# A change to a kernel

A Trainium2 kernel in Tile for eight cores. Each change is traced through the code before it is run; then its result is given, and at the end why.

## The inputs

From the reference program:

~~~python
D_MODEL = 2048
BATCH = 1
SEQ = 256
DEPTH = 1
BRANCH_W = D_MODEL // 2
N_BRANCHES = 3
CONV_A_WIDTH = 31
ATT_PATTERNS = ((128, 1), (512, 4), (2048, 16))
ATT_GROUPS = len(ATT_PATTERNS)
ATT_HEADS = 8
ATT_HEAD_DIM = BRANCH_W // ATT_HEADS
ATT_W = ATT_GROUPS * ATT_HEADS * ATT_HEAD_DIM
ATT_BLOCK = 128
CONV_C_WIDTH = 3
OFF_Q = 2 * BRANCH_W
OFF_K = OFF_Q + ATT_W
OFF_V = OFF_K + ATT_W
OFF_C = OFF_V + ATT_W
OFF_G = OFF_C + 3 * BRANCH_W
N_IN = OFF_G + N_BRANCHES * D_MODEL
MOE_EXPERTS = 64
MOE_TOPK = 8
MOE_GROUPS = 8
MOE_TOPK_GROUPS = 4
MOE_FFN = D_MODEL // 8
MOE_SHARED_FFN = MOE_FFN
MOE_ROUTED_SCALE = 2.5
MOE_BLOCK = 128
LN_EPS = 1e-5
NEG_INF = -1e30
kernel_name = "hybrid_gated_conformer_dilated_shortconv_moe"
_drawn_inputs = setup_float32
def setup_float32(seed: int = 0) -> dict:
    key = jax.random.key(0)
    ks = jax.random.split(key, 21)
    L, D, F = DEPTH, D_MODEL, MOE_FFN
    beta = (8.0 * DEPTH) ** -0.25
    def nrm(k, shape, scale):
        return jax.random.normal(k, shape, jnp.float32) * scale
    return {
        "x": nrm(ks[0], (BATCH, SEQ, D), 1.0),
        "w_in": nrm(ks[1], (L, D, N_IN), D ** -0.5),
        "conv_a_w": nrm(ks[2], (L, CONV_A_WIDTH, BRANCH_W), CONV_A_WIDTH ** -0.5),
        "conv_a_b": nrm(ks[3], (L, BRANCH_W), 0.01),
        "ln_a_g": 1.0 + nrm(ks[4], (L, BRANCH_W), 0.01),
        "ln_a_b": nrm(ks[5], (L, BRANCH_W), 0.01),
        "conv_c_w": nrm(ks[6], (L, CONV_C_WIDTH, BRANCH_W), CONV_C_WIDTH ** -0.5),
        "w_branch": nrm(ks[7], (L, N_BRANCHES, BRANCH_W, D), BRANCH_W ** -0.5),
        "w_out": nrm(ks[8], (L, D, D), D ** -0.5 * beta),
        "ln1_g": 1.0 + nrm(ks[9], (L, D), 0.01),
        "ln1_b": nrm(ks[10], (L, D), 0.01),
        "router_w": nrm(ks[11], (L, D, MOE_EXPERTS), D ** -0.5),
        "router_bias": nrm(ks[12], (L, MOE_EXPERTS), 0.01),
        "w_gate": nrm(ks[13], (L, MOE_EXPERTS, D, F), D ** -0.5),
        "w_up": nrm(ks[14], (L, MOE_EXPERTS, D, F), D ** -0.5),
        "w_down": nrm(ks[15], (L, MOE_EXPERTS, F, D), F ** -0.5 * beta),
        "ws_gate": nrm(ks[16], (L, D, MOE_SHARED_FFN), D ** -0.5),
        "ws_up": nrm(ks[17], (L, D, MOE_SHARED_FFN), D ** -0.5),
        "ws_down": nrm(ks[18], (L, MOE_SHARED_FFN, D), MOE_SHARED_FFN ** -0.5 * beta),
        "ln2_g": 1.0 + nrm(ks[19], (L, D), 0.01),
        "ln2_b": nrm(ks[20], (L, D), 0.01),
    }
def setup_float32(seed=0):
    import zlib
    import numpy as np
    out = dict(_drawn_inputs(seed))
    spreads = {}
    factors = {'conv_a_b': 3.419, 'ln_a_g': 4.488, 'ln_a_b': 10.77, 'ln2_g': 33.893, 'ln2_b': 33.377}
    for name, (base, spread) in spreads.items():
        noise = np.random.default_rng([zlib.crc32(name.encode()), seed]).standard_normal(out[name].shape)
        drawn = base * np.exp(spread * noise) if base else spread * noise
        out[name] = __import__('jax').numpy.asarray(drawn.astype(out[name].dtype))
    for name, factor in factors.items():
        out[name] = (out[name] * factor).astype(out[name].dtype)
    return out
def setup_inputs():
    return {k: jnp.asarray(v).astype(jnp.bfloat16) for k, v in setup_float32(0).items()}
~~~

## The kernel

This version passes the check below. Lines that stand in the diff are not repeated here, as marked.

~~~python
import math
import ml_dtypes
import numpy as np
import concourse.bass as bass
import concourse.tile as tile
from concourse import mybir
BF = mybir.dt.bfloat16
F32 = mybir.dt.float32
I32 = mybir.dt.int32
ACT = mybir.ActivationFunctionType
ALU = mybir.AluOpType
AX = mybir.AxisListType
SH = ("core_a", "core_b", "hbm")
ALPHA = 2.0 ** 0.25
EPS = 1e-5
OFF_G = 14336
def input_shard_spec():
    return {
        "conv_a_w": (None, None, SH),
        "conv_a_b": (None, SH),
        "ln_a_g": (None, SH),
        "ln_a_b": (None, SH),
        "conv_c_w": (None, None, SH),
        "w_branch": (None, None, None, SH),
        "w_out": (None, SH, None),
        "w_gate": (None, SH, None, None),
        "w_up": (None, SH, None, None),
# ... lines 28 to 50 stand in the diff
    t = np.zeros((8, 4), np.int32)
    t[:, 0] = e0
    t[:, 1] = e1
    t[7, 2] = 1
    return t
def kernel(tc, ins, outs):
    nc = tc.nc
    out = outs[0]
    x = ins["x"][0]
    w_in = ins["w_in"][0]
    cbf_d = nc.inline_tensor(_const_bf(), name="cbf")
    cf_d = nc.inline_tensor(_const_f32(), name="cf32")
    tab_d = nc.inline_tensor(_tab(), name="tab")
    pid = nc.partition_id()
    blk0 = nc.sync.value_load(tab_d[bass.ds(pid, 1), 0:1], min_val=0, max_val=19)
    blk1 = nc.sync.value_load(tab_d[bass.ds(pid, 1), 1:2], min_val=0, max_val=19)
    is7 = nc.vector.value_load(tab_d[bass.ds(pid, 1), 2:3], min_val=0, max_val=1)
    from contextlib import ExitStack
# ... lines 69 to 77 stand in the diff
        X1 = cst.tile([128, 8, 2, 256], BF, name="X1")
# ... lines 79 to 85 stand in the diff
        MX = Z[:].rearrange("p a b -> p (a b)")
        xn = wk.tile([128, 2, 2048], BF, name="xn", tag="xn")
# ... lines 88 to 96 stand in the diff
        def wload(src, shape):
            t = ring.tile([128, 2048], BF, name="w", tag="w")
            v = t[:]
            if len(shape) == 2:
                v = v.rearrange("p (a b) -> p a b", b=shape[1])
            nc.sync.dma_start(out=v, in_=src)
            return v
        win_k = w_in.rearrange("(k p) c -> p k c", p=128)
        def win_piece(col):
            return [wload(win_k[:, 8 * h:8 * h + 8, bass.ds(col, 256)], (8, 256)) for h in range(2)]
        pieces = [win_piece(blk0 * 1024 + 256 * j) for j in range(4)]
        rows = cst.tile([37, 128], BF, name="rows")
        nc.scalar.dma_start(out=rows[0:31, :], in_=ins["conv_a_w"][0])
        nc.scalar.dma_start(out=rows[31:34, :], in_=ins["conv_c_w"][0])
# ... lines 111 to 131 stand in the diff
        nc.scalar.dma_start(out=rbias[:], in_=ins["router_bias"][:, :].broadcast_to([32, 64]))
        wsg = [wload(ins["ws_gate"][0].rearrange("(k p) f -> p k f", p=128)[:, 8 * h:8 * h + 8], (8, 256)) for h in range(2)]
        wsu = [wload(ins["ws_up"][0].rearrange("(k p) f -> p k f", p=128)[:, 8 * h:8 * h + 8], (8, 256)) for h in range(2)]
        wsd = [wload(ins["ws_down"][0, 128 * j:128 * j + 128, :], (2048,)) for j in range(2)]
        xT = wk.tile([128, 16, 256], BF, name="xT", tag="xT")
        for g in range(4):
            pt = ps([128, 4, 256], BF)
            for kk in range(4):
                for t in range(2):
                    k = 4 * g + kk
                    nc.tensor.transpose(pt[:, kk, 128 * t:128 * t + 128], xn[:, t, 128 * k:128 * k + 128], ident)
            (nc.vector.tensor_copy if g % 2 else nc.scalar.copy)(xT[:, 4 * g:4 * g + 4, :], pt[:])
        pp = ps([128, 64], BF)
        nc.tensor.transpose(pp[:, 0:37], rows[:, :], ident[0:37, 0:37])
# ... lines 146 to 152 stand in the diff
                                     start=(k == 0), stop=(k == 15))
# ... lines 154 to 160 stand in the diff
                inc = cc.remote_dma_broadcast_einops(dst, src, remote_sem=s, **kw)
                cc.wait_inc(s, inc, acquire=[dst])
            for j in range(8):
                p = proj_piece(pieces[j])
                for t in range(2):
                    T = 2 * j + t
                    d = (T % 2) * 8 + T // 2 - T
                    pos = T + is7 * d if d else T
                    nc.vector.tensor_copy(Z[:, bass.ds(pos, 1), :], p[:, t:t + 1, :])
# ... lines 170 to 196 stand in the diff
            nc.tensor.matmul(pm[:].rearrange("p a f -> p (a f)"), cf[0:8, 2, :], G8[:], start=True, stop=True)
            mu = wk.tile([128, 256], F32, name="mu")
            va = wk.tile([128, 256], F32, name="va")
            nc.vector.tensor_scalar(mu[:], pm[:, 0], 1.0 / 1024, None, ALU.mult)
            nc.vector.tensor_tensor(th[:], mu[:], mu[:], ALU.mult)
            nc.vector.scalar_tensor_tensor(va[:], pm[:, 1], 1.0 / 1024, th[:], ALU.mult, ALU.subtract)
            nc.vector.tensor_scalar(va[:], va[:], EPS, None, ALU.add)
            nc.scalar.activation(va[:], va[:], ACT.Sqrt)
            nc.vector.reciprocal(va[:], va[:])
            nc.vector.tensor_tensor(ca[:, 0], ca[:, 0], mu[:], ALU.subtract)
            nc.vector.tensor_tensor(ca[:, 0], ca[:, 0], va[:], ALU.mult)
            nc.vector.tensor_scalar(ca[:, 0], ca[:, 0], prm[:, 35:36], prm[:, 36:37], ALU.mult, ALU.add)
            nc.scalar.activation(ca[:, 1], ca[:, 0], ACT.Tanh, scale=0.5)
            nc.vector.tensor_scalar(ca[:, 1], ca[:, 1], 0.5, 0.5, ALU.mult, ALU.add)
# ... lines 211 to 217 stand in the diff
            nc.vector.tensor_scalar(cacc[:], cp[:, 0:256], prm[:, 31:32], None, ALU.mult)
            for tp in range(1, 3):
                nc.vector.scalar_tensor_tensor(cacc[:], cp[:, tp:tp + 256], prm[:, 31 + tp:32 + tp], cacc[:], ALU.mult, ALU.add)
            nc.vector.tensor_tensor(act[2][:], cacc[:], X0[:, 2, :], ALU.mult)
            bcast(AC[2][:], act[2][:], repeat="R p f -> S p R f")
            Q = [X0[:, 5, :], X1[:, 1, 1, :], X1[:, 4, 1, :]]
            K = [X0[:, 6, :], X1[:, 2, 1, :], X1[:, 5, 1, :]]
            V = [X1[:, 0, 1, :], X1[:, 3, 1, :], X1[:, 6, 1, :]]
            vt = wk.tile([128, 3, 2, 128], BF, name="vt")
            pv = ps([128, 3, 2, 128], BF)
            for g in range(3):
                for t in range(2):
                    nc.tensor.transpose(pv[:, g, t, :], V[g][:, 128 * t:128 * t + 128], ident)
            nc.vector.tensor_copy(vt[:], pv[:])
            scale = 128.0 ** -0.5
            pat = ps([128, 2, 128])
            for qt in range(2):
                nk = qt + 1
                sA = ps([128, 4, 128])
                sB = ps([128, 2, 128]) if qt else None
                blocks = []
                for g in range(3):
                    for kt in range(nk):
                        b = len(blocks)
                        o = sA[:, b, :] if b < 4 else sB[:, b - 4, :]
                        mask = cbf[:, 1 + g, :] if kt == qt else cbf[:, 4 + g, :]
                        nc.tensor.matmul(o, Q[g][:, 128 * qt:128 * qt + 128], K[g][:, 128 * kt:128 * kt + 128], start=True, stop=False)
                        nc.tensor.matmul(o, ident, mask, start=False, stop=True)
                        blocks.append((g, kt))
                nb = len(blocks)
                mx = wk.tile([128, 4], F32, name=f"mx{qt}")
                nA = min(nb, 4)
                nc.vector.tensor_reduce(mx[:, 0:1], sA[:, 0:nA, :], AX.XY, ALU.max)
                if qt:
# ... lines 252 to 258 stand in the diff
                    nc.vector.tensor_tensor(mx[:, 2:3], mx[:, 2:3], mx[:, 3:4], ALU.add)
                nc.vector.reciprocal(mx[:, 2:3], mx[:, 2:3])
                nc.vector.tensor_scalar(P[:, 0:nb], P[:, 0:nb], mx[:, 2:3], None, ALU.mult)
                pT = ps([128, 6, 128], BF)
                for b in range(nb):
                    nc.tensor.transpose(pT[:, b, :], P[:, b, :], ident)
                PT = wk.tile([128, 6, 128], BF, name=f"PT{qt}")
                nc.vector.tensor_copy(PT[:, 0:nb], pT[:, 0:nb])
                for b, (g, kt) in enumerate(blocks):
# ... lines 268 to 275 stand in the diff
                for dtl in range(2):
                    for r in range(8):
                        nc.tensor.matmul(p[:, dtl, :], wb[n][:, r, 128 * dtl:128 * dtl + 128], AC[n][:, r, :], start=(r == 0), stop=(r == 7))
                if idx == 0:
                    nc.vector.tensor_tensor(mg[:], p[:], G[:, n], ALU.mult)
                else:
                    nc.vector.tensor_tensor(mt[:], p[:], G[:, n], ALU.mult)
                    if idx == 1:
                        nc.vector.tensor_tensor(mg[:], mg[:], mt[:], ALU.add)
                    else:
                        for dtl in range(2):
                            r_ = lambda a: a.rearrange("p (s t i) -> p t s i", t=2, i=16)
                            nc.vector.tensor_tensor(
                                mT[:, dtl].rearrange("p t (s i) -> p t s i", i=16),
                                r_(mg[:, dtl]), r_(mt[:, dtl]), ALU.add)
            def out_chunk(dst, p, i):
                (nc.vector.tensor_copy if i % 2 else nc.scalar.copy)(dst, p)
            for t in range(2):
                for c in range(4):
# ... lines 295 to 307 stand in the diff
                nc.scalar.activation(sq[:], y[:], ACT.Square, accum_out=s2[:, 1:2])
                pstat = ps([128, 2])
                nc.tensor.matmul(pstat[:], blkones, s2[:], start=True, stop=True)
                m3 = wk.tile([128, 4], F32, name="m3", tag="m3")
                nc.vector.tensor_copy(m3[:, 0:2], pstat[:])
                nc.vector.tensor_tensor(m3[:, 2:3], m3[:, 0:1], m3[:, 0:1], ALU.mult)
                nc.vector.tensor_tensor(m3[:, 1:2], m3[:, 1:2], m3[:, 2:3], ALU.subtract)
                nc.vector.tensor_scalar(m3[:, 1:2], m3[:, 1:2], EPS, None, ALU.add)
                nc.vector.memset(m3[:, 2:3], -0.5)
                nc.gpsimd.tensor_tensor(m3[:, 3:4], m3[:, 1:2], m3[:, 2:3], ALU.pow)
                nc.vector.tensor_scalar(y[:], y[:], m3[:, 0:1], m3[:, 3:4], ALU.subtract, ALU.mult)
                nc.vector.tensor_tensor(y[:], y[:], lnp[:, gi, :], ALU.mult)
                if dst_b is not None:
                    nc.vector.tensor_tensor(dst_b, y[:], lnp[:, gi + 1, :], ALU.add)
                if dst is not None:
                    nc.vector.tensor_tensor(dst, y[:], lnp[:, gi + 1, :], ALU.add)
            hf = cst.tile([128, 512], F32, name="hf")
            hb = cst.tile([128, 512], BF, name="hb")
# ... lines 326 to 343 stand in the diff
                    k = 4 * q + j
                    nc.tensor.matmul(plg[0:32, :], hTf[:, j, q, :], rw[:, k, :], start=(k == 0), stop=(k == 15))
            R = lambda shape, nm: wk.tile(shape, F32, name=nm)
            sc = R([32, 64], "sc")
            nc.scalar.activation(sc[:], plg[0:32, :], ACT.Tanh, scale=0.5)
            nc.vector.tensor_scalar(sc[:], sc[:], 0.5, 0.5, ALU.mult, ALU.add)
            ch = R([32, 64], "ch")
            nc.vector.tensor_tensor(ch[:], sc[:], rbias[:], ALU.add)
            g8 = R([32, 8, 8], "g8")
            for g in range(8):
                nc.vector.max(g8[:, g, :], ch[:, 8 * g:8 * g + 8])
            SENT = -1e30
            gs = R([32, 16], "gs")
            nc.vector.memset(gs[:], SENT)
            nc.vector.tensor_tensor(gs[:, 0:8], g8[:, :, 0], g8[:, :, 1], ALU.add)
            t8 = R([32, 8], "t8")
            nc.vector.max(t8[:], gs[:, 0:8])
            nc.vector.memset(t8[:, 4:8], SENT)
            gr = R([32, 16], "gr")
            nc.vector.match_replace(gr[:], t8[:], gs[:], -3e38)
            gm = R([32, 8], "gm")
            nc.vector.tensor_tensor(gm[:], gr[:, 0:8], gs[:, 0:8], ALU.is_equal)
            cm = R([32, 64], "cm")
            nc.vector.scalar_tensor_tensor(cm[:].rearrange("p (g e) -> p g e", g=8), gm[:].unsqueeze(2).broadcast_to([32, 8, 8]), SENT,
                                           ch[:].rearrange("p (g e) -> p g e", g=8), ALU.mult, ALU.add)
            e8 = R([32, 8], "e8")
            nc.vector.max(e8[:], cm[:])
            cr = R([32, 64], "cr")
            nc.vector.match_replace(cr[:], e8[:], cm[:], -3e38)
            nc.vector.tensor_tensor(cr[:], cr[:], cm[:], ALU.not_equal)
            wt = R([32, 64], "wt")
            ws = R([32, 1], "wsum")
            nc.vector.scalar_tensor_tensor(wt[:], cr[:], 1.0, sc[:], ALU.mult, ALU.mult, accum_out=ws[:])
            nc.vector.reciprocal(ws[:], ws[:])
            nc.vector.tensor_scalar(wt[:], wt[:], ws[:, 0:1], 2.5, ALU.mult, ALU.mult)
            bcast(W2[:], wt[:], rearrange="R (t i) (S e) -> S (R i) t e", sizes=dict(t=2, e=8))
            pg = ps([128, 4, 32])
            for o, ww in ((0, wsg), (2, wsu)):
                for ft in range(2):
                    for q in range(4):
                        for j in range(4):
                            k = 4 * q + j
                            nc.tensor.matmul(pg[:, o + ft, :], ww[k // 8][:, k % 8, 128 * ft:128 * ft + 128], hTb[:, j, q, :],
                                             start=(k == 0), stop=(k == 15))
            sg = R([128, 2, 32], "sg")
            nc.scalar.activation(sg[:], pg[:, 0:2], ACT.Tanh, scale=0.5)
# ... lines 390 to 450 stand in the diff
~~~

## The check

Each version is built for the chip and then run in the instruction-level simulator with its race detector on. The run must end, and the outputs must be finite and agree with the reference within bounds. A version can fail by a data race, a semaphore race, a deadlock, NaN or inf, wrong values, a read of memory that it has not written, or a refusal by the build. The simulator fills memory that was never written with NaN and refuses most reads of bytes that still belong to an earlier tile. Tile gives a tile its slot at its first write; tiles of one tag take their slots in the order in which the code first writes them, while other ready work may be reordered; a deadlock over slots is found when the kernel is built.

## Change 1, to the kernel above

~~~diff
--- before.py
+++ after.py
@@ -28,23 +28,27 @@
         "w_down": (None, SH, None, None),
     }
 def _const_bf():
-    c = np.zeros((128, 7, 128), np.float32)
+    c = np.zeros((128, 12, 128), np.float32)
     c[:, 0] = np.eye(128)
+    c[:, 8] = np.triu(np.ones((128, 128)), 1) + 512 * np.eye(128)
+    c[:, 9] = 1.0
+    c[:, 10:12] = np.arange(256).reshape(1, 2, 128)
     q = np.arange(128)[:, None]
     k = np.arange(128)[None, :]
     for g, dil in enumerate((1, 4, 16)):
         same = (q - k) % dil == 0
         c[:, 1 + g] = np.where((k <= q) & same, 0.0, -1e30)
         c[:, 4 + g] = np.where(same & ((k >= q) if g == 0 else True), 0.0, -1e30)
-    return c.reshape(128, 896).astype(ml_dtypes.bfloat16)
+    return c.reshape(128, 1536).astype(ml_dtypes.bfloat16)
 def _const_f32():
-    c = np.zeros((128, 3, 128), np.float32)
+    c = np.zeros((128, 4, 128), np.float32)
     c[:, 0] = np.eye(128)
     p = np.arange(128)
-    t, i = p // 64, p % 16
-    c[:, 1] = ((t[:, None] == t[None, :]) & (i[:, None] == i[None, :])) / 2048.0
+    c[:, 1] = (p[:, None] % 32 == p[None, :] % 32) / 2048.0
+    c[:, 3, 0] = 512 + p
+    c[:, 3, 1] = 640 + p
     c[:, 2] = 1.0
-    return c.reshape(128, 384)
+    return c.reshape(128, 512)
 def _tab():
     e0 = [0, 1, 11, 12, 13, 2, 5, 18]
     e1 = [8, 3, 6, 9, 4, 7, 10, 19]
@@ -69,9 +73,11 @@
     with ExitStack() as es:
         pool = lambda name, bufs, **kw: es.enter_context(tc.tile_pool(name=name, bufs=bufs, **kw))
         cst = pool("cst", 1)
-        ring = pool("ring", 17)
+        ring = pool("ring", 20)
         wk = pool("wk", 1)
-        psum = pool("ps", 8, space=bass.MemoryType.PSUM)
+        psum = pool("ps", 4, space=bass.MemoryType.PSUM)
+        def gu(shape, dt=F32):
+            return psum.tile(shape, dt, name="gu", tag="gu", bufs=2)
         def ps(shape, dt=F32, **kw):
             return psum.tile(shape, dt, name="ps", tag="ps", **kw)
         X0 = cst.tile([128, 8, 256], BF, name="X0")
@@ -79,7 +85,7 @@
         G8 = cst.tile([8, 512], F32, name="G8")
         AC = [cst.tile([128, 8, 256], BF, name=f"AC{n}") for n in range(3)]
         RS = cst.tile([128, 8, 512], BF, name="RS")
-        HA = cst.tile([128, 2, 2048], BF, name="HA")
+        HA = cst.tile([128, 4, 2, 512], BF, name="HA")
         W2 = cst.tile([128, 2, 8], F32, name="W2")
         Z = cst.tile([128, 16, 256], BF, name="Z")
         nc.gpsimd.memset(Z[:], 0.0)
@@ -88,9 +94,9 @@
         xr = x.rearrange("(t p) d -> p t d", p=128)
         for q in range(4):
             nc.sync.dma_start(out=xn[:, :, q * 512:(q + 1) * 512], in_=xr[:, :, q * 512:(q + 1) * 512])
-        cbf = cst.tile([128, 7, 128], BF, name="cbf")
-        nc.scalar.dma_start(out=cbf[:], in_=cbf_d[:, :].rearrange("p (a b) -> p a b", a=7))
-        cf = cst.tile([128, 3, 128], F32, name="cf")
+        cbf = cst.tile([128, 12, 128], BF, name="cbf")
+        nc.scalar.dma_start(out=cbf[:], in_=cbf_d[:, :].rearrange("p (a b) -> p a b", a=12))
+        cf = cst.tile([128, 4, 128], F32, name="cf")
         ident = cbf[:, 0, :]
         identf = cf[:, 0, :]
         blkones = cf[:, 1, :]
@@ -111,21 +117,17 @@
         nc.scalar.dma_start(out=rows[34:35, :], in_=ins["conv_a_b"][:, :])
         nc.scalar.dma_start(out=rows[35:36, :], in_=ins["ln_a_g"][:, :])
         nc.scalar.dma_start(out=rows[36:37, :], in_=ins["ln_a_b"][:, :])
-        nc.scalar.dma_start(out=cf[:], in_=cf_d[:, :].rearrange("p (a b) -> p a b", a=3))
+        nc.scalar.dma_start(out=cf[:], in_=cf_d[:, :].rearrange("p (a b) -> p a b", a=4))
         pieces += [win_piece(blk1 * 1024 + 256 * j) for j in range(4)]
         gpieces = [win_piece(pid * 256 + OFF_G + 2048 * n) for n in range(2)]
         wb = [wload(ins["w_branch"][0, n].rearrange("(r p) d -> p r d", p=128), (8, 256)) for n in range(3)]
         wo = [wload(ins["w_out"][0, 128 * j:128 * j + 128, :], (2048,)) for j in range(2)]
         lnp = cst.tile([128, 4, 512], BF, name="lnp")
         for j, nm in enumerate(("ln1_g", "ln1_b", "ln2_g", "ln2_b")):
-            v = ins[nm][0].rearrange("(q o c) -> q o c", q=4, o=1).broadcast_to([4, 16, 512])
-            for t in range(2):
-                nc.scalar.dma_start(out=lnp[64 * t:64 * t + 64, j, :], in_=v)
+            nc.scalar.dma_start(out=lnp[:, j, :],
+                                in_=ins[nm][0].rearrange("(q o c) -> q o c", q=4, o=1).broadcast_to([4, 32, 512]))
         xs = cst.tile([128, 512], BF, name="xs")
-        for t in range(2):
-            nc.scalar.dma_start(
-                out=xs[64 * t:64 * t + 64, :],
-                in_=x[bass.ds(pid * 32 + 16 * t, 16), :].rearrange("i (q c) -> q i c", q=4))
+        nc.scalar.dma_start(out=xs[:], in_=x[bass.ds(pid * 32, 32), :].rearrange("i (q c) -> q i c", q=4))
         rwb = cst.tile([128, 16, 64], BF, name="rwb")
         nc.scalar.dma_start(out=rwb[:], in_=ins["router_w"][0].rearrange("(k p) e -> p k e", p=128))
         rbias = cst.tile([32, 64], BF, name="rbias")
@@ -146,7 +148,7 @@
         prm = cst.tile([128, 37], F32, name="prm")
         nc.vector.tensor_copy(prm[:], pp[:, 0:37])
         def proj_piece(pc):
-            p = ps([128, 2, 256])
+            p = gu([128, 4, 256])
             for t in range(2):
                 for k in range(16):
                     nc.tensor.matmul(p[:, t, :], pc[k // 8][:, k % 8, 128 * t:128 * t + 128], xT[:, k, :],
@@ -154,7 +156,7 @@
             return p
         groups = [list(range(8))]
         shared = [X0, X1, G8, *AC, RS, HA, W2]
-        with tc.collective(replica_groups=groups, shared_outs=[s[:] for s in shared], sems=11) as cc:
+        with tc.collective(replica_groups=groups, shared_outs=[s[:] for s in shared], sems=14) as cc:
             sems = list(cc.sems)
             def bcast(dst, src, **kw):
                 s = sems.pop()
@@ -170,27 +172,27 @@
                 if j == 3:
                     bcast(X0[:], Z[:, 0:8, :], rearrange="R p S f -> S p R f")
             bcast(X1[:], Z[:], rearrange="R p (b S) f -> S p R b f")
-            G = wk.tile([128, 3, 2, 256], BF, name="G")
+            G = wk.tile([128, 3, 2, 256], F32, name="G", tag="G")
             for n in range(2):
                 p = proj_piece(gpieces[n])
-                nc.scalar.activation(G[:, n], p[:], ACT.Tanh, scale=0.5)
+                nc.scalar.activation(G[:, n], p[:, 0:2], ACT.Tanh, scale=0.5)
             nc.scalar.activation(G[:, 2], X1[:, 7], ACT.Tanh, scale=0.5)
             for n in range(3):
                 nc.vector.tensor_scalar(G[:, n], G[:, n], 0.5, 0.5, ALU.mult, ALU.add)
             th = wk.tile([128, 256], F32, name="th")
             nc.scalar.activation(th[:], X0[:, 1, :], ACT.Tanh, scale=0.5)
             nc.vector.tensor_scalar(th[:], th[:], 0.5, 0.5, ALU.mult, ALU.add)
-            ap_ = wk.tile([128, 286], BF, name="apad")
+            ap_ = wk.tile([128, 286], F32, name="apad")
             nc.vector.memset(ap_[:, 0:30], 0.0)
             nc.vector.tensor_tensor(ap_[:, 30:286], th[:], X0[:, 0, :], ALU.mult)
-            ca = wk.tile([128, 2, 256], F32, name="ca")
+            ca = wk.tile([128, 2, 256], F32, name="ca", tag="ca")
             nc.vector.tensor_scalar(ca[:, 0], ap_[:, 0:256], prm[:, 0:1], prm[:, 34:35], ALU.mult, ALU.add)
             for tp in range(1, 31):
                 nc.vector.scalar_tensor_tensor(ca[:, 0], ap_[:, tp:tp + 256], prm[:, tp:tp + 1], ca[:, 0], ALU.mult, ALU.add)
             nc.vector.tensor_tensor(ca[:, 1], ca[:, 0], ca[:, 0], ALU.mult)
             pst = ps([128, 512])
             nc.tensor.matmul(pst[0:1, :], cf[:, 2, 0:1], ca[:].rearrange("p a f -> p (a f)"), start=True, stop=True)
-            st1 = wk.tile([1, 512], F32, name="st1")
+            st1 = wk.tile([1, 512], F32, name="st1", tag="st1")
             nc.scalar.copy(st1[:], pst[0:1, :])
             bcast(G8[:], st1[:], repeat="R p f -> S (R p) f")
             pm = ps([128, 2, 256])
@@ -211,7 +213,7 @@
             act = [wk.tile([128, 256], BF, name=f"act{n}") for n in range(3)]
             nc.vector.tensor_tensor(act[0][:], ca[:, 0], ca[:, 1], ALU.mult)
             bcast(AC[0][:], act[0][:], repeat="R p f -> S p R f")
-            cp = wk.tile([128, 258], BF, name="cp")
+            cp = wk.tile([128, 258], F32, name="cp")
             nc.vector.memset(cp[:, 0:2], 0.0)
             nc.vector.tensor_tensor(cp[:, 2:258], X0[:, 3, :], X0[:, 4, :], ALU.mult)
             cacc = wk.tile([128, 256], F32, name="cacc")
@@ -252,7 +254,7 @@
                     nc.vector.tensor_reduce(mx[:, 1:2], sB[:], AX.XY, ALU.max)
                     nc.vector.tensor_tensor(mx[:, 0:1], mx[:, 0:1], mx[:, 1:2], ALU.max)
                 nc.vector.tensor_scalar(mx[:, 0:1], mx[:, 0:1], -scale, None, ALU.mult)
-                P = wk.tile([128, 6, 128], BF, name=f"P{qt}")
+                P = wk.tile([128, 6, 128], BF, name=f"P{qt}", tag=f"P{qt}")
                 nc.scalar.activation(P[:, 0:nA], sA[:, 0:nA, :], ACT.Exp, bias=mx[:, 0:1], scale=scale, accum_out=mx[:, 2:3])
                 if qt:
                     nc.scalar.activation(P[:, 4:6], sB[:], ACT.Exp, bias=mx[:, 0:1], scale=scale, accum_out=mx[:, 3:4])
@@ -268,8 +270,8 @@
                     nc.tensor.matmul(pat[:, qt, :], vt[:, g, kt, :], PT[:, b, :], start=(b == 0), stop=(b == nb - 1))
                 nc.scalar.copy(act[1][:, 128 * qt:128 * qt + 128], pat[:, qt, :])
             bcast(AC[1][:], act[1][:], repeat="R p f -> S p R f")
-            mg = wk.tile([128, 2, 256], F32, name="mg")
-            mt = wk.tile([128, 2, 256], F32, name="mt")
+            mg = wk.tile([128, 2, 256], F32, name="mg", tag="mg")
+            mt = wk.tile([128, 2, 256], F32, name="mt", tag="mt")
             mT = wk.tile([128, 2, 2, 128], BF, name="mT")
             for idx, n in enumerate((0, 2, 1)):
                 p = ps([128, 2, 256])
@@ -295,13 +297,13 @@
                     p = ps([128, 512])
                     for dtl in range(2):
                         nc.tensor.matmul(p[:], mT[:, dtl, t, :], wo[dtl][:, 512 * c:512 * c + 512], start=(dtl == 0), stop=(dtl == 1))
-                    out_chunk(MX[:, 512 * (4 * t + c):512 * (4 * t + c + 1)], p[:], c)
+                    out_chunk(MX[:, 512 * (2 * c + t):512 * (2 * c + t + 1)], p[:], c)
             pat_rs = "R (S i) (m c) -> S (m i) R c"
             bcast(RS[:], MX, rearrange=pat_rs, sizes=dict(i=16, c=512))
             def layer_norm(rs, base, base_scale, gi, dst, dst_b, pacc, start):
                 for r in range(8):
                     nc.tensor.matmul(pacc[:], ident, rs[:, r, :], start=(start and r == 0), stop=(r == 7))
-                y = wk.tile([128, 512], F32, name="y", tag="y")
+                y = wk.tile([128, 512], F32, name="y", tag="st1")
                 sq = wk.tile([128, 512], F32, name="sq", tag="sq")
                 s2 = wk.tile([128, 2], F32, name="s2", tag="s2")
                 nc.vector.scalar_tensor_tensor(y[:], base, base_scale, pacc[:], ALU.mult, ALU.add, accum_out=s2[:, 0:1])
@@ -326,18 +328,18 @@
             pa = ps([128, 512])
             layer_norm(RS, xs[:], ALPHA, 0, hf[:], hb[:], pa, True)
             pat_ag = "R (m i) c -> S (R i) (m c)"
-            bcast(HA[:].rearrange("p t c -> p (t c)"), hb[:], repeat=pat_ag, sizes=dict(i=16))
-            rw = wk.tile([128, 16, 64], F32, name="rw")
+            bcast(HA[:].rearrange("p q t c -> p (q t c)"), hb[:], repeat=pat_ag, sizes=dict(i=16))
+            rw = wk.tile([128, 16, 64], F32, name="rw", tag="G")
             nc.scalar.copy(rw[:], rwb[:])
             pht = ps([128, 4, 128])
             for j in range(4):
                 nc.tensor.transpose(pht[:, j, :], hf[:, 128 * j:128 * j + 128], identf)
-            hTf = wk.tile([128, 4, 4, 32], F32, name="hTf")
+            hTf = wk.tile([128, 4, 4, 32], F32, name="hTf", tag="mg")
             hTb = wk.tile([128, 4, 4, 32], BF, name="hTb")
             for j in range(4):
-                v = pht[:, j, :].rearrange("p (t q i) -> p q t i", t=2, q=4)
-                nc.vector.tensor_copy(hTf[:, j].rearrange("p q (t i) -> p q t i", t=2), v)
-                nc.scalar.copy(hTb[:, j].rearrange("p q (t i) -> p q t i", t=2), v)
+                v = pht[:, j, :].rearrange("p (q i) -> p q i", q=4)
+                nc.vector.tensor_copy(hTf[:, j], v)
+                nc.scalar.copy(hTb[:, j], v)
             plg = ps([128, 64])
             for q in range(4):
                 for j in range(4):
@@ -390,61 +392,146 @@
             nc.vector.scalar_tensor_tensor(sg[:], sg[:], 1.0, pg[:, 0:2], ALU.add, ALU.mult)
             sa = wk.tile([128, 2, 32], BF, name="sa")
             nc.vector.scalar_tensor_tensor(sa[:], sg[:], 0.5, pg[:, 2:4], ALU.mult, ALU.mult)
-            apd = wk.tile([128, 2, 4, 2, 4, 16], BF, name="apd")
+            apd = wk.tile([128, 2, 4, 4, 32], BF, name="apd", tag="mt")
             nc.gpsimd.memset(apd[:], 0.0)
             for q in range(4):
                 for f in range(2):
-                    nc.vector.tensor_copy(apd[:, f, q, :, q, :], sa[:, f].rearrange("p (t i) -> p t i", t=2))
+                    nc.vector.tensor_copy(apd[:, f, q, q, :], sa[:, f])
             shp = psum.tile([128, 512], F32, name="shp", tag="ps")
             for q in range(4):
                 for f in range(2):
-                    nc.tensor.matmul(shp[:], apd[:, f, q].rearrange("p t a i -> p (t a i)"), wsd[f][:, 512 * q:512 * q + 512],
+                    nc.tensor.matmul(shp[:], apd[:, f, q].rearrange("p a i -> p (a i)"), wsd[f][:, 512 * q:512 * q + 512],
                                      start=(q == 0 and f == 0), stop=(q == 3 and f == 1))
-            shs = wk.tile([128, 512], F32, name="shs")
+            shs = wk.tile([128, 512], F32, name="shs", tag="P0")
             nc.vector.scalar_tensor_tensor(shs[:], hf[:], ALPHA, shp[:], ALU.mult, ALU.add)
-            hT = wk.tile([128, 16, 256], BF, name="hT", tag="xn")
-            for g in range(4):
-                pt = ps([128, 4, 256], BF)
-                for kk in range(4):
-                    for t in range(2):
-                        k = 4 * g + kk
-                        nc.tensor.transpose(pt[:, kk, 128 * t:128 * t + 128], HA[:, t, 128 * k:128 * k + 128], ident)
-                (nc.vector.tensor_copy if g % 2 else nc.scalar.copy)(hT[:, 4 * g:4 * g + 4, :], pt[:])
-            acc = [wk.tile([128, 2048], F32, name=f"acc{t}", tag="acc1" if t else "xT") for t in range(2)]
+            kr = lambda nm, e: ins[nm][0, e].rearrange("(k p) f -> p k f", p=128)
+            wg, wu = [], []
             for e in range(8):
-                kr = lambda nm: ins[nm][0, e].rearrange("(k p) f -> p k f", p=128)
-                wg = [wload(kr("w_gate")[:, 8 * h:8 * h + 8], (8, 256)) for h in range(2)]
-                wu = [wload(kr("w_up")[:, 8 * h:8 * h + 8], (8, 256)) for h in range(2)]
-                wd = [wload(ins["w_down"][0, e, 128 * j:128 * j + 128, :], (2048,)) for j in range(2)]
-                pgu = []
-                for ww in (wg, wu):
-                    p = ps([128, 2, 256])
+                wg.append([wload(kr("w_gate", e)[:, 8 * h:8 * h + 8], (8, 256)) for h in range(2)])
+                wu.append([wload(kr("w_up", e)[:, 8 * h:8 * h + 8], (8, 256)) for h in range(2)])
+            wd = [[wload(ins["w_down"][0, 2 * g:2 * g + 2, :, 512 * q:512 * q + 512].rearrange("e (f p) d -> p (e f) d", p=128), (4, 512))
+                   for g in range(4)] for q in range(4)]
+            tri_ones = cbf[:, 8:10, :].rearrange("p a b -> p (a b)")
+            zero_tri = cbf[:, 7:9, :].rearrange("p a b -> p (a b)")
+            ones = cbf[:, 9, :]
+            tri = cbf[:, 8, :]
+            iota = cbf[:, 10:12, :].rearrange("p a b -> p (a b)")
+            selb = wk.tile([128, 2, 8], BF, name="selb")
+            nc.vector.tensor_scalar(selb[:], W2[:], 0.0, None, ALU.is_gt)
+            ppos = ps([128, 3, 8])
+            nc.tensor.matmul(ppos[:, 2, :], ones, selb[:, 0, :], start=True, stop=False)
+            nc.tensor.matmul(ppos[:, 2, :], ones, selb[:, 1, :], start=False, stop=True)
+            nc.tensor.matmul(ppos[:, 0, :], tri, selb[:, 0, :], start=True, stop=True)
+            nc.tensor.matmul(ppos[:, 1, :], ones, selb[:, 0, :], start=True, stop=False)
+            nc.tensor.matmul(ppos[:, 1, :], tri, selb[:, 1, :], start=False, stop=True)
+            cnt = wk.tile([1, 8], I32, name="cnt")
+            nc.vector.tensor_scalar(cnt[:], ppos[0:1, 2, :], 1.0, None, ALU.max)
+            posm = wk.tile([128, 2, 8], F32, name="posm")
+            nc.vector.tensor_scalar(posm[:], ppos[:, 0:2, :], -512.0, None, ALU.add)
+            w2h = wk.tile([128, 2, 8], BF, name="w2h")
+            w2l = wk.tile([128, 2, 8], BF, name="w2l")
+            nc.vector.tensor_copy(w2h[:], W2[:])
+            nc.vector.tensor_tensor(w2l[:], W2[:], w2h[:], ALU.subtract)
+            engs = {"pe": nc.tensor, "act": nc.scalar, "dve": nc.vector}
+            shp1, shp2 = {}, {}
+            for e in range(8):
+                for nm, eng in engs.items():
+                    n = eng.value_load(cnt[0:1, e:e + 1], min_val=1, max_val=256)
+                    if nm == "pe":
+                        shp1[nm, e] = eng.shape_register(e)
+                        eng.move_shape([shp1[nm, e]], [[(1, n)]])
+                    else:
+                        shp2[nm, e] = eng.shape_register(e)
+                        eng.move_shape([shp2[nm, e]], [[(1, n), (256, 2)]])
+            SelT = Z[:].rearrange("p (e s) f -> p e s f", s=2)
+            AS = X1
+            gub = [gu([128, 4, 256]) for _ in range(2)]
+            for g_ in gub:
+                nc.vector.memset(g_[:], 0.0)
+            XT, SEL, AT, WS = {}, {}, {}, {}
+            def stage_a(e):
+                sel = SEL[e] = wk.tile([128, 2, 256], BF, name="sel", tag="sel", bufs=4)
+                for t in range(2):
+                    nc.vector.tensor_scalar(sel[:, t, :], iota, posm[:, t, e:e + 1], None, ALU.is_equal)
+                if e % 2 == 0:
+                    pb = ps([128, 2, 256])
+                    for j in range(2):
+                        nc.tensor.matmul(pb[:, j, :], selb[:, 0, e + j:e + j + 1].broadcast_to([128, 128]), tri_ones, start=True, stop=False)
+                        nc.tensor.matmul(pb[:, j, :], selb[:, 1, e + j:e + j + 1].broadcast_to([128, 128]), zero_tri, start=False, stop=True)
+                    for sb in range(2):
+                        nc.vector.tensor_scalar(SelT[:, e:e + 2, sb, :], pb[:], cf[:, 3, sb:sb + 1], None, ALU.is_equal)
+                xt = XT[e] = wk.tile([128, 16, 256], BF, name="xt", tag="xT" if e % 2 else "xn")
+                sr = shp1["pe", e]
+                for kk in range(8):
+                    pg_ = ps([128, 2, 256])
+                    for j in range(2):
+                        k = 2 * kk + j
+                        for t in range(2):
+                            nc.tensor.matmul(pg_[:, j, :].shape_from_register(sr), HA[:, k // 4, t, 128 * (k % 4):128 * (k % 4) + 128],
+                                             sel[:, t, :].shape_from_register(sr), start=(t == 0), stop=(t == 1))
+                    if kk % 2:
+                        q_ = shp2["dve", e]
+                        nc.vector.tensor_copy(xt[:, 2 * kk:2 * kk + 2, :].shape_from_register(q_), pg_[:].shape_from_register(q_))
+                    else:
+                        q_ = shp2["act", e]
+                        nc.scalar.activation(xt[:, 2 * kk:2 * kk + 2, :].shape_from_register(q_), pg_[:].shape_from_register(q_), ACT.Copy)
+            def stage_b(e):
+                g_ = gub[e % 2]
+                xt = XT[e]
+                sr = shp1["pe", e]
+                for o, ww in ((0, wg[e]), (2, wu[e])):
                     for ft in range(2):
                         for k in range(16):
-                            nc.tensor.matmul(p[:, ft, :], ww[k // 8][:, k % 8, 128 * ft:128 * ft + 128], hT[:, k, :], start=(k == 0), stop=(k == 15))
-                    pgu.append(p)
-                eg = wk.tile([128, 2, 256], F32, name="eg", tag="eg")
-                nc.scalar.activation(eg[:], pgu[0][:], ACT.Tanh, scale=0.5)
-                nc.vector.scalar_tensor_tensor(eg[:], eg[:], 1.0, pgu[0][:], ALU.add, ALU.mult)
-                ea = wk.tile([128, 2, 256], BF, name="ea", tag="ea", bufs=2)
-                nc.vector.scalar_tensor_tensor(ea[:], eg[:], 0.5, pgu[1][:], ALU.mult, ALU.mult)
-                for t in range(2):
-                    for c in range(4):
+                            nc.tensor.matmul(g_[:, o + ft, :].shape_from_register(sr), ww[k // 8][:, k % 8, 128 * ft:128 * ft + 128],
+                                             xt[:, k, :].shape_from_register(sr), start=(k == 0), stop=(k == 15))
+                eg = wk.tile([128, 2, 256], F32, name="eg", tag="ca")
+                nc.scalar.activation(eg[:], g_[:, 0:2], ACT.Tanh, scale=0.5)
+                nc.vector.scalar_tensor_tensor(eg[:], eg[:], 1.0, g_[:, 0:2], ALU.add, ALU.mult)
+                ea = AT[e] = wk.tile([128, 2, 256], BF, name="ea", tag="ea", bufs=2)
+                nc.vector.scalar_tensor_tensor(ea[:], eg[:], 0.5, g_[:, 2:4], ALU.mult, ALU.mult)
+            def stage_c(e):
+                ea = AT[e]
+                pw = ps([128, 2])
+                for sb in range(2):
+                    for m, (t, w_) in enumerate(((0, w2h), (1, w2h), (0, w2l), (1, w2l))):
+                        nc.tensor.matmul(pw[:, sb:sb + 1], SEL[e][:, t, 128 * sb:128 * sb + 128], w_[:, t, e:e + 1], start=(m == 0), stop=(m == 3))
+                wsl = wk.tile([128, 2], F32, name="wsl", tag="wsl", bufs=2)
+                nc.vector.tensor_copy(wsl[:], pw[:])
+                pt = ps([128, 2, 256], BF)
+                for sb in range(2):
+                    for f in range(2):
+                        nc.tensor.transpose(pt[:, sb, 128 * f:128 * f + 128], ea[:, f, 128 * sb:128 * sb + 128], ident)
+                asl = wk.tile([128, 2, 256], BF, name="asl", tag="asl", bufs=2)
+                for sb in range(2):
+                    nc.scalar.activation(asl[:, sb, :], pt[:, sb, :], ACT.Copy, scale=wsl[:, sb:sb + 1])
+                pas = ps([128, 2, 256])
+                for f in range(2):
+                    for sb in range(2):
+                        nc.tensor.matmul(pas[:, f, :], asl[:, sb, 128 * f:128 * f + 128], SelT[:, e, sb, :], start=(sb == 0), stop=(sb == 1))
+                nc.vector.tensor_copy(AS[:, e], pas[:])
+            ET = mybir.EngineType
+            with tc.manual_schedule(engines={ET.PE}):
+                stage_a(0)
+                stage_a(1)
+                for e in range(8):
+                    stage_b(e)
+                    if e + 2 < 8:
+                        stage_a(e + 2)
+                    if e >= 1:
+                        stage_c(e - 1)
+                stage_c(7)
+                for q in range(4):
+                    for t in range(2):
                         p = ps([128, 512])
-                        for f in range(2):
-                            nc.tensor.matmul(p[:], ea[:, f, 128 * t:128 * t + 128], wd[f][:, 512 * c:512 * c + 512], start=(f == 0), stop=(f == 1))
-                        a = acc[t][:, 512 * c:512 * c + 512]
-                        if e == 0:
-                            nc.vector.tensor_scalar(a, p[:], W2[:, t, e:e + 1], None, ALU.mult)
-                        elif e < 7:
-                            nc.vector.scalar_tensor_tensor(a, p[:], W2[:, t, e:e + 1], a, ALU.mult, ALU.add)
-                        else:
-                            nc.vector.scalar_tensor_tensor(MX[:, 512 * (4 * t + c):512 * (4 * t + c + 1)], p[:], W2[:, t, e:e + 1], a, ALU.mult, ALU.add)
-            bcast(RS[:], MX, rearrange=pat_rs, sizes=dict(i=16, c=512))
+                        for m in range(16):
+                            nc.tensor.matmul(p[:], AS[:, m // 2, m % 2, 128 * t:128 * t + 128], wd[q][m // 4][:, m % 4, :], start=(m == 0), stop=(m == 15))
+                        out_chunk(MX[:, 512 * (2 * q + t):512 * (2 * q + t + 1)], p[:], t)
+            for q in range(4):
+                bcast(RS[32 * q:32 * q + 32], MX[:, 1024 * q:1024 * q + 1024], rearrange="R (S i) (t c) -> S (t i) R c", sizes=dict(i=16, c=512))
             pb = ps([128, 512])
             ob = wk.tile([128, 512], BF, name="ob")
             layer_norm(RS, shs[:], 1.0, 2, None, ob[:], pb, True)
-            bcast(HA[:].rearrange("p t c -> p (t c)"), ob[:], repeat=pat_ag, sizes=dict(i=16))
-        orow = out[0].rearrange("(r t i) d -> t r i d", t=2, i=16)
+            bcast(HA[:].rearrange("p q t c -> p (q t c)"), ob[:], repeat=pat_ag, sizes=dict(i=16))
+        orow = out[0].rearrange("(r t i) (q c) -> t r i q c", t=2, i=16, q=4)
         for t in range(2):
-            nc.sync.dma_start(out=orow[t], in_=HA[:, t, :])
+            nc.sync.dma_start(out=orow[t], in_=HA[:, :, t, :])
~~~

### Trace

1. Hunks in order.
- Constants: `cbf` 7→12 planes, `cf` 3→4, `blkones` now `p % 32`.
- Pools: ring 17→20; PSUM `ps` 8→4 plus new tag `gu`, bufs=2. `HA` becomes [128,4,2,512].
- `lnp` and `xs` loads are re-laid as (q, 32 rows).
- `proj_piece` uses `gu`; sems 11→14; `G`, `apad` and `cp` become F32.
- Tags are shared: `G`/`rw`, `ca`/`eg`, `st1`/`y`, `mg`/`hTf`, `mt`/`apd`, `P0`/`shs`, `xn` and `xT`/`xt`.
- MX chunk order is 2c+t; `hTf`, `hTb` and `apd` are re-laid.
- The dense expert loop becomes gather, FFN and scatter with shape registers; RS goes out in four broadcasts; the output store changes.

2. Layout. `mT` uses "(s t i)", so token = 32s+16t+i sits in tile t, partition 16s+i. Chunk m = 2c+t lands at receiver partition 16m+i = 32c+16t+i. `xs` "i (q c) -> q i c" puts token offset 16t+i, quarter q at 32q+16t+i, which agrees. `lnp` repeats quarter q over 32 rows. `blkones` must join the four quarters of one token; those share p % 32, which is what it tests.

3. `HA`: "R (m i) c -> S (R i) (m c)" gives partition 16R+i and free (q t c), since m = 2q+t. Stage_a reads `HA[:, k // 4, t, ...]` at column 128*(k % 4): k=5 is quarter 1, column 128, hence feature 640 = 128*5. The store's `HA[:, :, t, :]` goes to (r, i, q, c), in agreement. `pht` columns are 32q+i, so "p (q i)" is right, and k = 4q+j matches. `apd[:, f, q, q, :]` gives stationary column 32q+i, matching `hf` rows.

4. Semaphores popped: X0, X1, G8, AC0, AC2, AC1, RS, HA, W2 is 9; four RS quarters make 13; the last HA makes 14. The pool is 14. Each quarter uses `MX[:, 1024*q:...]`, chunks 2q and 2q+1, into RS rows 32q..32q+31; all four are waited on through `acquire=[dst]` before the second layer norm.

5. PSUM banks. `gu` [128,4,256] F32 is 4096 B, two banks, times two is 4 banks; `ps` 4 × 1 bank; total 8, which the Trainium skill's PSUM page gives as the whole. Could four `ps` slots deadlock in attention? `pat` gets its slot after `pT` of qt=0. At qt=1 the live tiles are `pat`, `sA`, `sB`, then `pT`: four, and `sA` is freed by its Exp. No fifth tile is needed to release any of them.

6. SBUF total, padded to 32 B.
- cst: 4096+8192+2048+12288+8192+8192+64+8192+3072+2048+256+4096+1024+2048+128+160+2048+1024 = 67168.
- Ring: 20×4096 = 81920; sum 149088.
- wk: xn and xT 16384, G 6144, th 1024, apad 1152, ca 2048, st1 2048, mu/va 2048, act 1536, cp 1056, cacc 1024, vt 1536, mx 64, P0 2048, P1 1536, PT 3072, mg 2048, mt 2048, mT 1024, sq 2048, s2/m3 64, hTb 1024 = 50976. Router and `sg`/`sa` add 2176; selb..w2l 192; sel 4096; ea 2048; wsl 64; asl 2048; ob 1024. Sum 62624.
- Total 211712 against about 212,800. It fits with about 1,100 B to spare.

7. Positions. Plane 8 is strict upper ones plus 512 on the diagonal. `ppos[:, 0]` for token m is the count of earlier selected tokens, plus 512 if m is selected. After −512, selected tokens hold 0..n−1 and the others are negative, so `is_equal` with iota 0..255 (exact in bf16) selects correctly. For t=1, `ones` adds the first tile's total. The `SelT` path adds `tri_ones` and `zero_tri` (plane 7 is zero) and compares with 512+slot; an unselected token holds at most 256. Each `ppos` group finishes before the next `start=True`, so cleared bits lose nothing.

8. Partial widths. `cnt` is max(count,1), so n≥1. `pg_` is written over n columns and evacuated with (1,n),(256,2), the row step of both `pg_` and `xt`. Stage_b reads n columns of `xt`. Then `g_[:, 0:2]` is read over all 256 columns: are the tails unwritten? `nc.vector.memset(g_[:], 0.0)` wrote both `gub` tiles, and they are not reallocated. Later tails hold expert e−2's finite values. `start=True` clears bits, not data. In stage_c, `wsl` for slots ≥ n is a sum over empty `SEL` columns, hence 0, and the `SelT` rows are 0 too. Stale finite activations are multiplied away.

9. Slots in the expert pipeline. PE order is a0 a1 b0 a2 b1 a3 c0 b2 a4 c1 … b7 c6 c7. `sel` has 4 slots; a4 needs sel0, last read in c0, which is earlier. `ea` has 2; b2 needs ea0, read by c0. `xt` even/odd: a2 needs b0, a3 needs b1. Middle trip e=4: a6 reuses sel2, whose c2 ran in trip 3. At the last trip no stage_a remains, and c7 closes. `wd` queues behind gate and up tiles in the ring; all users of those precede the down matmuls. No cycle appears.

10. Reuse of Z and X1. `SelT` overwrites Z, the source of the first RS broadcast; it depends on W2 from all cores, each of which had received RS first. `AS = X1` is written after Q, K, V and `G[:, 2]` are read, and after X1's `acquire`. MX then overwrites `SelT` after the matmuls that read it. The last HA broadcast needs every core's RS quarters, which need that core's stage_a finished, so no remote write meets a live read of HA.

11. Scatter: `AS[:, m // 2, m % 2]` with `wd[q][m // 4][:, m % 4]`: m=6 is expert 3, f=0; group 1 covers experts 2 and 3, index 2 is (e=1,f=0). Expert stride is twice f's, so "(e f)" merges. Weights enter as bf16 hi plus lo, then one bf16 rounding in `asl`: a small error.

12. Operands: each vector instruction has at most one PSUM tensor; GpSimd touches only SBUF (`apd`); transposes write bf16 from bf16. The Trainium skill does not say how shape registers or a value load on PE behave in the builder, so that remains the open risk.

13. No fault was found. The riskiest access is the full read of `g_` after a partial write, closed by the `gub` memset and by zero `wsl`. The tightest margin is SBUF, about 1,100 B. The forecast is a pass.

Verdict before the run: it passes the check (chance of passing: 75 in 100).

### Result

The version passed the check.

## Why change 1 passed

A near version deadlocked:

~~~text
concourse.bass_interp.DeadlockException: Deadlock detected!
Tile sel_1863 (needed by I-1864, InstTensorScalarPtr from kernel.py::455) is waiting for a slot of tag 'sel' (without tag= or offset=, a tile's tag is its name) of pool 'wk' (bufs=3); all of that tag's slots are held by sel_1555, sel_1614, sel_1735.
Tile w_1135 (needed by I-1136, InstDMACopy from kernel.py::108) is waiting for a slot of tag 'w' (without tag= or offset=, a tile's tag is its name) of pool 'ring' (bufs=17); all of that tag's slots are held by w_1101, w_1103, w_1105, w_1107, w_1109, w_1111, w_1113, w_1115, w_1117, w_1119, w_1121, w_1123, w_1125, w_1127, w_1129, w_1131, w_1133.
[cut]
~~~

From that version to this one (the hunks that bear on the fault; 10 others are left out):

~~~diff
--- before.py
+++ after.py
@@ -74,5 +74,5 @@
         pool = lambda name, bufs, **kw: es.enter_context(tc.tile_pool(name=name, bufs=bufs, **kw))
         cst = pool("cst", 1)
-        ring = pool("ring", 17)
+        ring = pool("ring", 20)
         wk = pool("wk", 1)
         psum = pool("ps", 4, space=bass.MemoryType.PSUM)
@@ -451,5 +451,5 @@
             XT, SEL, AT, WS = {}, {}, {}, {}
             def stage_a(e):
-                sel = SEL[e] = wk.tile([128, 2, 256], BF, name="sel", tag="sel", bufs=3)
+                sel = SEL[e] = wk.tile([128, 2, 256], BF, name="sel", tag="sel", bufs=4)
                 for t in range(2):
                     nc.vector.tensor_scalar(sel[:, t, :], iota, posm[:, t, e:e + 1], None, ALU.is_equal)
~~~

The weak point is the `sel` tag in `stage_a`. Under `tc.manual_schedule(engines={ET.PE})` TensorE keeps the written order: a0, a1, b0, a2, b1, a3, c0, b2, a4, c1. Stage_c(e) is the last reader of `SEL[e]`, so when a3 starts, sel 0, 1 and 2 are all unreleased and sel 3 is needed as well. `bufs=4` provides it. From a4 on each tile has a free slot: a4 takes sel 0's after c0, and a6 takes sel 2's after c2.

The near version has `bufs=3` in the same order. Its message says `sel_1863` waits while `sel_1555, sel_1614, sel_1735` hold every slot: the fourth tile, a3's. The gaps between the four names, 59, 121 and 128, are exactly the tiles and instructions that a0, then a1 with b0, then a2 with b1 create in the printed code, so c0 had not been written before a3. c0, which would release the first, stands behind a3's gathers on TensorE, and those need the new `sel`. That is the cycle.

The `w_1135` line is likely a consequence: with TensorE stopped, b2 and later stages release no weights. No run with ring 20 and `bufs=3` is shown; that pair would leave the cycle untouched.

The deciding rule, that a tile takes a slot at its first write and keeps it until its last access, here stage_c's read, comes from Tile's rules and the message.

On a chip. No chip run of this version is shown, and a pass in the simulator leaves that open.

The trace in hindsight. Step 9 decided it: it writes out the PE order with a3 before c0, counts 4 `sel` slots and finds that "a4 needs sel0, last read in c0, which is earlier". It leaves unsaid that three slots would fail at a3. One clause is false, without harm: step 12 says that "transposes write bf16 from bf16", but the four `pht` transposes write F32 from the F32 `hf`. Recounted: cst 67168, ring 81920, wk 62624, total 211712, spare about 1,100; 14 semaphores; 4+4 banks. Step 13 named the `g_` tails as the riskiest access and SBUF as the tightest margin; the near run shows the `sel` count, which has no spare slot at a3. Step 12's open doubt, shape registers and the value load on PE, is settled for builder and simulator only.

To carry over. When a manual schedule pins one engine's order across software-pipelined stages, find for each tag the point in that order where the most tiles are needed already and still have their last reader to come (here four `sel` tiles at a3), and require at least that many slots.
